# A change to a kernel

A Trainium2 kernel in raw Bass. Each change is traced through the code before it is run; then its result is given, and at the end why.

## The inputs

From the reference program:

~~~python
D_MODEL = 1024
BATCH = 1
SEQ = 512
DEPTH = 1
EPS = 1e-6
CONV_WIDTH = 4
N_BRANCHES = 3
GMLP_WIDTH = D_MODEL
GMLP_GROUPS = 8
GMLP_GROUP_DIM = GMLP_WIDTH // GMLP_GROUPS
GMLP_CHUNK = 128
LRU_WIDTH = D_MODEL
LRU_HEADS = 8
LRU_HEAD_DIM = LRU_WIDTH // LRU_HEADS
LRU_C = 8.0
SSD_WIDTH = D_MODEL
SSD_HEAD_DIM = 64
SSD_HEADS = SSD_WIDTH // SSD_HEAD_DIM
SSD_GROUPS = 4
SSD_HEADS_PER_GROUP = SSD_HEADS // SSD_GROUPS
SSD_STATE = 128
SSD_CHUNK = 128
SSD_CONV_DIM = SSD_WIDTH + 2 * SSD_GROUPS * SSD_STATE
MLP_HIDDEN = 4 * D_MODEL
GMLP_IN = 2 * GMLP_WIDTH
LRU_IN = 2 * LRU_WIDTH
SSD_IN = SSD_WIDTH + SSD_CONV_DIM + SSD_HEADS
GATE_IN = N_BRANCHES * D_MODEL
D_IN = GMLP_IN + LRU_IN + SSD_IN + GATE_IN
SPLIT_POINTS = (GMLP_IN,
                GMLP_IN + LRU_IN,
                GMLP_IN + LRU_IN + SSD_WIDTH,
                GMLP_IN + LRU_IN + SSD_WIDTH + SSD_CONV_DIM,
                GMLP_IN + LRU_IN + SSD_IN)
DEPTH_2 = 2
MEM_LEN = 256
D_FF = 2816
def setup_inputs(seed=0):
    out = dict(first_inputs(seed))
    for name, value in second_inputs(seed + 1).items():
        if name != "x":
            out[name + "_2"] = value
    return out
def setup_inputs(seed=0):
    import zlib
    import numpy as np
    out = dict(_drawn_inputs(seed))
    spreads = {}
    factors = {'lru_b_r': 5.982,
     'lru_b_i': 3.912,
     'ffn1_norm_2': 5.429,
     'mix_norm_2': 3.491,
     'conf_dw_b_2': 6.214,
     'conf_ln_g_2': 36.245,
     'conf_ln_b_2': 36.623,
     'xa_norm_2': 8.0,
     'mem_norm_2': 8.0,
     'ffn2_norm_2': 8.0,
     'final_norm_2': 32.283}
    for name, (base, spread) in spreads.items():
        noise = np.random.default_rng([zlib.crc32(name.encode()), seed]).standard_normal(out[name].shape)
        drawn = base * np.exp(spread * noise) if base else spread * noise
        out[name] = __import__('jax').numpy.asarray(drawn.astype(out[name].dtype))
    for name, factor in factors.items():
        out[name] = (out[name] * factor).astype(out[name].dtype)
    return out
~~~

## The kernel

This version passes the check below. Parts that the changes do not touch are left out, as marked.

~~~python
from contextlib import ExitStack
import numpy as np
import concourse.bass as bass
from concourse import mybir
P = 128
S = 512
D = 1024
KT = D // P
NB = S // P
MEM = 256
EPS = 1e-6
LN_EPS_2 = 1e-5
# ... lines 13 to 19 left out
IDX_SCALE = 0.0625
CONV_TAPS = 31
# ... lines 22 to 37 left out
for _b, _items in enumerate(BATCHES):
    _r = 0
    for _n, _c in _items:
        COL[_n] = _b * P + _r
# ... lines 42 to 48 stand in the diff
for _l in range(2):
    for _i, _n in enumerate(FFN_PARTS):
        PHASES += [(f"f1u{_l}{_i}", _n, 8), (f"f1d{_l}{_i}", 4, _n)]
    PHASES += [(f"kidx{_l}", 1, 8), (f"qidx{_l}", 1, 8), (f"conv{_l}", 5, 8), (f"q{_l}", 2, 8), (f"k{_l}", 2, 8),
               (f"vv{_l}", 2, 8), (f"xk{_l}", 4, 8), (f"xv{_l}", 4, 8),
               (f"mwo{_l}", 4, 8), (f"xq{_l}", 4, 8), (f"xo{_l}", 4, 8)]
    for _i, _n in enumerate(FFN_PARTS):
        PHASES += [(f"f2u{_l}{_i}", _n, 8), (f"f2d{_l}{_i}", 4, _n)]
P0, NPAIR, KTS = {}, {}, {}
_at = 0
for _name, _n, _k in PHASES:
    P0[_name], NPAIR[_name], KTS[_name] = _at, _n, _k
# ... lines 61 to 63 left out
BANK = {}
# ... lines 65 to 80 left out
for _name, _n, _k in PHASES:
    BASE[_name] = tuple(_acc)
    _acc = [a + _n * d for a, d in zip(_acc, INCS[kind(_name)])]
LANDED = []
_slot = [0, 0]
for _name, _n, _k in PHASES:
    for _i in range(_n):
# ... lines 88 to 91 left out
def loop_pairs(eng, name, body, unroll=False, peel=0):
# ... lines 93 to 108 left out
        self.sem, self.name, self.n = sem, name, 0
    def mark(self, *key):
        self.n += 1
        Signal.marks[self.name, key] = self.n
        return 1
    def at(self, *key):
        return Signal.marks.get((self.name, key), 1)
def cut(t, i, n=S):
    if isinstance(i, int):
        return t[:, i * n:(i + 1) * n]
    return t[:, bass.ds(i * n, n)]
def build_program(nc, A, out):
    names = [n for n, _, _ in PHASES]
    last_pair = TOTAL - 1
    with ExitStack() as ctx:
        def sb(name, shape, dt=F32):
            return ctx.enter_context(nc.sbuf_tensor(name, shape, dt))
        def sem(name):
            return ctx.enter_context(nc.semaphore(name))
        def signal(name):
            return Signal(sem(name), name)
        raw = sb("raw", [P, 2, KT, 256])
        w_hi = sb("w_hi", [P, 2, KT, P], F32R)
        w_lo = sb("w_lo", [P, 2, KT, P], F32R)
        xn_hi = sb("xn_hi", [P, KT * S], F32R)
        xn_lo = sb("xn_lo", [P, KT * S], F32R)
# ... lines 135 to 138 left out
        ident, ones, causal, rot, qcausal = (consts[:, i * P:(i + 1) * P] for i in range(5))
# ... lines 140 to 142 left out
        stat = sb("stat", [P, S])
        rstd = sb("rstd", [P, S])
        small = sb("small", [P, 256])
        size = 37 * S + 8
        arena = sb("arena", [P, size])
        def tmp(i, n=S):
            return temps[:, i * S:i * S + n]
        def at(off, *shape):
            n = int(np.prod(shape))
            assert off + n <= size, (off, shape, size)
            v = arena[:, off:off + n]
            if len(shape) == 1:
                return v
            dims = "abcd"[:len(shape)]
            return v.rearrange(f"p ({' '.join(dims)}) -> p {' '.join(dims)}", **dict(zip(dims[:-1], shape[:-1])))
# ... lines 158 to 161 left out
        G = [ctx.enter_context(nc.psum_tensor(f"G{i}", [P, S], F32)) for i in range(4)]
        B = [ctx.enter_context(nc.psum_tensor(f"B{i}", [P, S], F32)) for i in range(4)] + G
        s_load = [sem("s_load0"), sem("s_load1")]
        s_whi, s_wlo = sem("s_weights_hi"), sem("s_weights_lo")
        s_mm, s_free = sem("s_panels_multiplied"), sem("s_pairs_evacuated")
# ... lines 167 to 169 left out
        s_const, s_par, s_gw, s_gb, s_lw, s_sp, s_mem, s_pos, s_out = (sem("s_" + n) for n in (
            "const_in", "params_in", "gmlp_w_in", "gmlp_rows_in", "lru_w_in", "ssd_params_in", "mem_in",
            "pos_in", "out"))
        full = signal("s_bank_full")
        norm_a, norm_v = signal("s_norm_act"), signal("s_norm_vector")
# ... lines 175 to 177 left out
        xbc_v, xbc_a = signal("s_xbc_vector"), signal("s_xbc_act")
        ssd_v, ssd_a = signal("s_ssd_vector"), signal("s_ssd_act")
# ... lines 180 to 189 left out
        T = S
# ... lines 191 to 193 left out
        vt = arena[:, 16 * T:24 * T]
# ... lines 195 to 203 left out
        lru_w = at(8 * T, 2, 8, P)
        xpad = [at(x * T, S + 3) for x in (32, 36)]
# ... lines 206 to 226 stand in the diff
        mem_t = arena[:, 10 * T:14 * T]
        ang = [at((14 + i) * T, T) for i in range(5)]
# ... lines 229 to 347 left out
        def _(sp):
            load_x(sp, 0)
            load_x(sp, 1)
            for name in names:
                def load(i, n, q, landed):
                    if not isinstance(n, int) or n >= 2:
                        sp.wait_ge(s_wlo, 2 * n - 2)
                    for (ks, cs), src in source(name, i):
                        sp.dma_start(raw[:, q, ks, cs], src).then_inc(s_load[q], 16)
# ... lines 357 to 359 left out
                sp.wait_ge(*((turn_v.sem, turn_v.at("out", t, 1)) if t % 2 else (turn_a.sem, turn_a.at("out", t, 1))))
                sp.dma_start(out[0, t * P:(t + 1) * P, :], v_out(t)).then_inc(s_out, 16)
# ... lines 362 to 373 stand in the diff
                pe.matmul(bank[:, :], ident[0:16, hh:hh + 1].to_broadcast([16, P]), acs[0:16, :],
                          start=True, stop=True).then_inc(full.sem, full.mark("row", g, r))
            row(0)
# ... lines 377 to 384 stand in the diff
                         (ssd_v, ("xdt", g, k)), rest_in)
                bank = take(("cb", g), (ssd_v, ("cb", g)), rest_in)
                for c in range(NB):
                    cs = slice(c * P, (c + 1) * P)
# ... lines 389 to 391 left out
                pe.wait_ge(ssd_a.sem, ssd_a.at("b_tok", g))
                pe.wait_ge(ssd_v.sem, ssd_v.at("xdd", g))
# ... lines 394 to 399 left out
                for r in range(4):
# ... lines 401 to 408 left out
                    for c in range(NB):
                        cs = slice(c * P, (c + 1) * P)
# ... lines 411 to 434 left out
                        pe.wait_ge(conv_p.sem, conv_p.at("add", l, adds["conf", CONV_TAPS - 1, k]))
# ... lines 436 to 467 left out
                    pe.wait_ge(dsa_a.sem, dsa_a.at("exp", l, i + 1))
# ... lines 469 to 501 left out
        def _(pe):
# ... lines 503 to 511 left out
            def take(key, until, among=None):
                if among:
                    b = among[banks.get(among, 0) % len(among)]
                    banks[among] = banks.get(among, 0) + 1
                else:
                    b = banks["next"] % banks["count"]
                    banks["next"] += 1
                if banks["until"][b] is not None:
                    s_, k_ = banks["until"][b]
                    pe.wait_ge(s_.sem, s_.at(*k_))
                banks["until"][b] = until
                BANK[key] = b
                return B[b]
            def turn(key, blocks, until, among=None):
                bank, m = take(key, until, among), None
                for o, src in enumerate(blocks):
                    m = pe.transpose(bank[0:src.shape[1], o * P:o * P + src.shape[0]], src,
                                     ident[0:src.shape[0], 0:src.shape[0]])
                m.then_inc(full.sem, full.mark(*key))
# ... lines 531 to 548 left out
            xn, y = (xn_hi, xn_lo), (y_hi, y_lo)
            def gemm(name, first, second=None, width=S, unroll=False, ready=None, after=None):
                loop_pairs(pe, name,
                           lambda i, n, q, landed: pair(name, i, n, q, first, second or first, width, ready, after),
                           unroll=unroll or P0[name] < 2, peel=2 if ready else 0)
# ... lines 554 to 558 left out
            def by_tile(sig, key, panel_=0):
                def ready(k, kt):
                    if k == panel_:
                        pe.wait_ge(sig.sem, sig.at(*key, kt))
                return ready
            def sums_after_first(r):
                return lambda i, k: norm_pe(r) if (i, k) == (0, 0) else None
            def y_ready(base, nk):
                def ready(k, kt):
                    if k == 0:
                        pe.wait_ge(s_yl, base - (nk - 1 - kt))
# ... lines 570 to 573 left out
            for b in range(4):
                n = sum(c for _, c in BATCHES[b])
                turn(("par", b), [prow[0:n, b, :]], (turn_v, ("par", b)))
            pe.wait_ge(norm_v.sem, norm_v.at("xs", 2))
# ... lines 578 to 587 stand in the diff
                    for g in range(0, 8, 4):
                        turn(("w_sp", g), [w_sp[:, g + x, :] for x in range(4)], (gmlp_v, ("w_sp", g)))
                if (i, k) in ((0, 1), (1, 0)):
                    pe.wait_ge(s_free, P0["v"] + 4)
# ... lines 592 to 605 left out
                pe.wait_ge(lru_v.sem, lru_v.at("conv", jj))
# ... lines 607 to 610 left out
            for name, i in SLOTS:
                n = P0[f"{name}{i}"]
                pair(f"{name}{i}", i, n, n % 2, xn, xn if name == "lru" else y, S,
                     by_tile(gmlp_v, ("lo",), 1) if (name, i) == ("ga", 0) else None)
                if (name, i) == ("lru", 0):
                    mix()
                if (name, i) == ("lru", 1):
                    lru_gates(0)
# ... lines 619 to 625 stand in the diff
                    if k == 0 and i + P0[name] > P0[f"xk{l}"]:
                        pe.wait_ge(kv_a.sem, kv_a.at("out", l, x // 2 - 2))
                    else:
                        pe.wait_ge(s_free, n)
                    pe.wait_ge(s_wlo, 2 * n + k + 1)
                for kt in range(4 * (x % 2), 4 * (x % 2) + 4):
                    if x < 2:
                        pe.wait_ge(norm_v.sem, norm_v.at("mem_lo", l, kt))
# ... lines 634 to 636 left out
                if x % 2:
                    m.then_inc(s_mm, 1)
            def panel_of_gb(p):
                i, k = p // 2, p % 2
                n = P0["gb"] + i
                if p == 0:
                    pe.wait_ge(lru_v.sem, lru_v.at("lo", KT - 1))
                if k == 0 and i:
                    pe.wait_ge(s_ao, BASE["gb"][0] + i)
                else:
# ... lines 647 to 653 stand in the diff
                bank = take(("zsum", g), (z_v, ("var", g)))
                for k in range(2):
                    pe.wait_ge(z_a.sem, z_a.at("square", g, k))
                    m = pe.matmul(bank[:, :], ones, tmp(k), start=k == 0, stop=k == 1)
# ... lines 658 to 663 left out
                gemm(f"up{p}", xn, ready=None if p else by_tile(norm_v, ("lo", 1)), after=None if p else sums_after_first(1))
# ... lines 665 to 705 left out
            for l in range(2):
                def ffn(f, r):
                    for part in range(3):
                        first, last = (f, l, part) == ("f1", 0, 0), (f, l, part) == ("f2", 1, 2)
                        gemm(f"{f}u{l}{part}", xn, ready=None if part else by_tile(norm_v, ("lo", 2 if first else r)),
                             after=None if part else both_sums if first else sums_after_first(r))
                        gemm(f"{f}d{l}{part}", y, ready=y_ready(BASE[f"{f}d{l}{part}"][2], FFN_PARTS[part]),
                             after=memory if first else out_first_half if last else None, unroll=first or last)
# ... lines 714 to 717 left out
                for name in MIX:
                    gemm(f"{name}{l}", xn, unroll=True, after=between(name),
                         ready=by_tile(norm_v, ("lo", r + 1)) if name == "kidx" else None)
# ... lines 721 to 724 left out
                        pe.wait_ge(conv_v.sem, conv_v.at("lo", l, 1))
# ... lines 726 to 728 left out
                gemm(f"xq{l}", xn, ready=by_tile(norm_v, ("lo", r + 2)), after=sums_after_first(r + 2))
# ... lines 730 to 733 left out
                gemm(f"xo{l}", y, ready=by_tile(xa_v, ("lo", l)))
                ffn("f2", r + 3)
            bank = take(("norm", 14), (norm_v, ("var", 14)))
            pe.wait_ge(norm_v.sem, norm_v.at("summed", 14, KT - 1))
# ... lines 738 to 741 left out
            pe.wait_ge(norm_a.sem, norm_a.at("gained", KT - 1))
            for t in range(NB):
# ... lines 744 to 763 stand in the diff
                    act.wait_ge(full.sem, full.at("st", g - 1, 1))
                act.activation(b_tok[:, :, :].rearrange("p c n -> p (c n)"), B[BANK.get(("b_tok", g), 0)][:, :], ACT.Copy)\
                   .then_inc(ssd_a.sem, ssd_a.mark("b_tok", g))
                def exponentials(r):
                    act.wait_ge(full.sem, full.at("row", g, r))
                    if 4 * g + r >= 2:
                        act.wait_ge(ssd_v.sem, ssd_v.at("ce", (4 * g + r - 2) // 4, (r - 2) % 4))
                    act.activation(head_exp[r % 2], B[BANK.get(("row", g, r), 0)][:, :], ACT.Exp)\
                       .then_inc(ssd_a.sem, ssd_a.mark("row", g, r))
                exponentials(0)
                for r in range(4):
                    act.wait_ge(ssd_v.sem, ssd_v.at("min", g, r))
# ... lines 776 to 781 left out
        def tap_product(act, l, kind_, t, k):
            if kind_ == "conf":
                src, w, acc = av[k][:, t:t + S], col("conf_dw_2", (l * CONV_TAPS + t) * 2 + k), cv[k]
                act.wait_ge(s_free, P0[f"conv{l}"] + 2)
            else:
                src, w, acc = hc[k][:, t:t + S], col("sc_dw_2", (l * 3 + t) * 2 + k), tmp(2 + k)
# ... lines 788 to 795 left out
                    act.wait_ge(conv_p.sem, conv_p.at("add", l, a - 4))
                ins = act.activation(tap_buffers[a % 4], src, ACT.Copy, scale=w)
            ins.then_inc(conv_a.sem, conv_a.mark("product", l, kind_, t, k))
        def dsa_act(act, l, prep, product):
# ... lines 800 to 802 left out
            def kv_out(p):
# ... lines 804 to 807 left out
                    act.wait_ge(conv_a.sem, conv_a.at("product", l, *products[-1]))
                dst = cut(xk if name[1] == "k" else xvt, 2 * i + k, MEM)
# ... lines 810 to 824 left out
                                   accum_out=p_sums[:, c:c + 1]).then_inc(dsa_a.sem, dsa_a.mark("exp", l, s))
# ... lines 826 to 853 left out
                    act.wait_ge(conv_v.sem, conv_v.at("stat", l, 1))
# ... lines 855 to 885 left out
                                   accum_out=small[:, 154 + s % 2:155 + s % 2]).then_inc(xa_a.sem, xa_a.mark("exp", l, s))
# ... lines 887 to 902 left out
        def _(act):
            chain = [0]
            def link(ins):
                chain[0] += 1
                ins.then_inc(s_act, 1)
                act.wait_ge(s_act, chain[0])
            def prep(n, q, landed, k):
                if isinstance(n, int) and n + 1 > last_pair:
                    return
                act.wait_ge(s_load[1 - q], landed)
                act.wait_ge(s_mm, 2 * n + (k + 1))
                act.activation(w_hi[:, k], raw[:, 1 - q, :, k * P:(k + 1) * P], ACT.Copy).then_inc(s_whi, 1)
            def product(n, k):
                act.wait_ge(s_mm, 2 * n + (k + 1))
            def evacuate(name, store, unroll=False):
                def body(i, n, q, landed):
                    for k in range(2):
                        prep(n, q, landed, k)
                        if k == 0 and (not isinstance(n, int) or n >= 1):
                            act.wait_ge(s_free, n)
                        product(n, k)
                        ins = store(i, k, G[2 * q + k])
                        if k == 1:
                            ins.then_inc(s_free, 1)
                loop_pairs(act, name, body, unroll=unroll)
# ... lines 928 to 960 left out
            def only_prep(name, more=None):
                def body(i, n, q, landed):
                    for k in range(2):
                        prep(n, q, landed, k)
                        if more:
                            more(i, k, n)
                loop_pairs(act, name, body, unroll=bool(more))
# ... lines 968 to 993 left out
            def gained(j):
                act.activation(cut(h_gained, j), cut(h, j), ACT.Copy, scale=col("final_norm_2", j))\
                   .then_inc(norm_a.sem, norm_a.mark("gained", j))
                if j == 5:
                    for t in range(NB):
# ... lines 999 to 1006 stand in the diff
            for b in range(1, 4):
                load_params(act, b)
            act.wait_ge(s_const, 16)
            act.activation(small[:, 228:229], ones[:, 0:1], ACT.Sqrt)
            for t in range(NB):
                act.wait_ge(s_x[t], 16)
                if t >= 2:
                    act.wait_ge(norm_a.sem, norm_a.at("square", 0, t - 2))
# ... lines 1015 to 1023 stand in the diff
            act.activation(xs[:, 3, :], x_in[:, 3, :], ACT.Copy, scale=x_rstd[:, 3:4]).then_inc(norm_a.sem, norm_a.mark("xs", 3))
            act.wait_ge(turn_v.sem, turn_v.at("par", 0))
            for j in range(KT):
# ... lines 1027 to 1033 stand in the diff
                    prep(n, n % 2, LANDED[n + 1], k)
                    if k == 0:
                        act.wait_ge(s_free, n)
                    product(n, k)
# ... lines 1038 to 1055 left out
                act.wait_ge(lru_v.sem, lru_v.at("conv", j - 2) if j >= 2 else lru_v.at("pads"))
# ... lines 1057 to 1100 left out
                       .then_inc(lru_a.sem, lru_a.mark("exp"))
# ... lines 1102 to 1105 left out
            for i in range(NPAIR["xbc"]):
                n = P0["xbc"] + i
                q = n % 2
                for k in range(2):
# ... lines 1110 to 1114 left out
                    act.wait_ge(xbc_v.sem, xbc_v.at("pads") if j < 4 else xbc_v.at("conv", j - 4))
# ... lines 1116 to 1118 left out
                    else:
                        ins.then_inc(xbc_a.sem, xbc_a.mark("x", j))
                for k in range(2):
                    j = 2 * i + k
                    act.wait_ge(xbc_v.sem, xbc_v.at("conv", j))
                    if j == 8:
                        act.wait_ge(lru_v.sem, lru_v.at("lo", KT - 1))
                    act.activation(cut(xbc, j), cacc[k], ACT.Silu).then_inc(xbc_a.sem, xbc_a.mark("silu", j))
# ... lines 1127 to 1133 stand in the diff
                prep(n, n % 2, LANDED[n + 1], k)
                if k == 0:
                    act.wait_ge(s_free, n)
                    product(n, 0)
                    act.activation(tmp(5), G[0][:, :], ACT.Sigmoid, bias=col("b_gate", 8 + i)).then_inc(s_ao, 1)
            ssd_act(act, link, after_panel_of_gb)
            def group_squares(g):
                for k in range(2):
# ... lines 1142 to 1144 left out
                    act.activation(tmp(k), cut(xbc, 2 * g + k), ACT.Square).then_inc(z_a.sem, z_a.mark("square", g, k))
# ... lines 1146 to 1170 left out
                        ins.then_inc(z_a.sem, z_a.mark("silu", 2 * i))
# ... lines 1172 to 1213 left out
            for l in range(2):
# ... lines 1215 to 1228 left out
                for p, (name, i, k) in enumerate(mix):
# ... lines 1230 to 1236 left out
                    if name in ("qidx", "q", "k"):
# ... lines 1238 to 1240 left out
                        dst = cut(qi if name == "qidx" else qkv, 2 * i + k + (4 if name == "k" else 0))
# ... lines 1242 to 1244 left out
                    if p in index_heads:
                        b, heads = index_heads[p]
                        w = (b + 1) * P
                        for x in heads:
# ... lines 1249 to 1251 left out
                            act.activation(relus[x % 2][:, 0:w], B[BANK.get(("idx", l, b, x), 0)][:, 0:w], ACT.Relu,
                                           scale=IDX_SCALE).then_inc(dsa_a.sem, dsa_a.mark("idx", l, b, x))
# ... lines 1254 to 1268 left out
            act.wait_ge(norm_v.sem, norm_v.at("rstd", 14))
            for t in (0, 2):
# ... lines 1271 to 1304 stand in the diff
                return sst[:, :, h0:h0 + 2][:, :, :, None].to_broadcast([P, NB, 2, 64])
            def differences(g, r):
# ... lines 1307 to 1309 left out
                dve.wait_ge(ssd_a.sem, ssd_a.at("row", g, r))
                if hh >= 2:
                    dve.wait_ge(ssd_v.sem, ssd_v.at("m", *before))
                dve.tensor_tensor(d.rearrange("p (c l) -> p c l", c=NB),
                                  B[BANK.get(("row", g, r), 0)][:, :].rearrange("p (c l) -> p c l", c=NB),
                                  sst[:, :, 32 + hh:33 + hh].to_broadcast([P, NB, P]), ALU.subtract)\
                   .then_inc(ssd_v.sem, ssd_v.mark("seg", g, r))
# ... lines 1317 to 1346 left out
                dve.wait_ge(ssd_a.sem, ssd_a.at("ends"))
# ... lines 1348 to 1411 left out
                   .then_inc(conv_v.sem, conv_v.mark("stat", l, 0))
                dve.wait_ge(conv_v.sem, conv_v.at("stat", l, 0))
# ... lines 1414 to 1429 left out
                dve.wait_ge(dsa_a.sem, dsa_a.at("exp", l, 8 * b + HEADS2 - 1))
# ... lines 1431 to 1465 left out
                       .then_inc(conv_v.sem, conv_v.mark("stat", l, 1))
# ... lines 1467 to 1474 left out
                        lo_of(cut(y_lo, k), cv[k], cut(y_hi, k)).then_inc(conv_v.sem, conv_v.mark("lo", l, k))
# ... lines 1476 to 1492 left out
                    dve.wait_ge(xa_a.sem, xa_a.at("exp", l, s))
# ... lines 1494 to 1502 left out
                            .then_inc(xa_v.sem, xa_v.mark("lo", l, 2 * x + d))
        @block.vector
        def _(dve):
            count = {"n": 0, "more": 0}
            def link(ins):
                count["n"] += 1
                ins.then_inc(s_dve, 1)
                dve.wait_ge(s_dve, count["more"] + count["n"])
# ... lines 1511 to 1520 left out
            def prep_lo(n, q, k):
                if isinstance(n, int) and n + 1 > last_pair:
                    return
                dve.wait_ge(s_whi, 2 * n + (k + 3))
                dve.tensor_tensor(w_lo[:, k], raw[:, 1 - q, :, k * P:(k + 1) * P], w_hi[:, k].bitcast(F32), ALU.subtract)\
                   .then_inc(s_wlo, 1)
            def only_prep(name, extra=None):
                def body(i, n, q, landed):
                    for k in range(2):
                        prep_lo(n, q, k)
                        if extra:
                            extra(2 * i + k)
                loop_pairs(dve, name, body, unroll=bool(extra) or P0[name] < 2)
            def product(n, k):
                dve.wait_ge(s_mm, 2 * n + (k + 1))
# ... lines 1536 to 1574 left out
                                             ALU.mult, ALU.subtract).then_inc(norm_v.sem, norm_v.mark("lo", r, j))
# ... lines 1576 to 1650 left out
            def scaled(name, dst, r=None):
                def body(i, n, q, landed):
                    first = r is not None and isinstance(i, int) and i == 0
# ... lines 1654 to 1682 left out
            def both_rstds():
                dve.wait_ge(norm_a.sem, norm_a.at("std", 4))
                link(dve.reciprocal(rstd[:, :], tmp(4)))
# ... lines 1686 to 1704 stand in the diff
                dve.tensor_copy(par[:, b * P:b * P + n], B[BANK.get(("par", b), 0)][:, 0:n])\
                   .then_inc(turn_v.sem, turn_v.mark("par", b))
# ... lines 1707 to 1713 left out
            dve.reciprocal(x_rstd, x_sums).then_inc(norm_v.sem, norm_v.mark("rstd", 0))
            dve.wait_ge(norm_v.sem, norm_v.at("rstd", 0))
# ... lines 1716 to 1730 stand in the diff
                        dve.wait_ge(full.sem, full.at("w_sp", g))
                        dve.tensor_tensor(w_spT[:, g:g + 4, :], B[BANK.get(("w_sp", g), 0)][:, :].rearrange("p (g t) -> p g t", g=4),
                                          causal[:, None, :].to_broadcast([P, 4, P]), ALU.mult)\
                           .then_inc(gmlp_v.sem, gmlp_v.mark("w_sp", g))
                    for q in range(2):
# ... lines 1736 to 1741 stand in the diff
                        for o in range(2):
                            ins = dve.bn_stats(small[:, s0 + 6 * o:s0 + 6 * o + 6], v_tok[:, t, o * S:(o + 1) * S])
# ... lines 1744 to 1762 left out
                        dve.wait_ge(gmlp_v.sem, gmlp_v.at("lo", g - 2))
# ... lines 1764 to 1775 left out
                            .then_inc(gmlp_v.sem, gmlp_v.mark("lo", g - 1))
            def lru_rate():
                dve.wait_ge(lru_a.sem, lru_a.at("exp"))
# ... lines 1779 to 1795 left out
                ins.then_inc(lru_v.sem, lru_v.mark("conv", j))
# ... lines 1797 to 1813 left out
                lo_of(cut(y_lo, j), cut(lru_y, j), cut(y_hi, j)).then_inc(lru_v.sem, lru_v.mark("lo", j))
# ... lines 1815 to 1837 left out
            for i in range(NPAIR["xbc"]):
# ... lines 1839 to 1842 left out
                for k in range(2):
# ... lines 1844 to 1848 left out
                    if i >= 1:
                        dve.wait_ge(xbc_a.sem, xbc_a.at("silu", j - 2))
# ... lines 1851 to 1856 left out
                            link(ins)
                    ins.then_inc(xbc_v.sem, xbc_v.mark("conv", j))
# ... lines 1859 to 1865 stand in the diff
                prep_lo(n, n % 2, k)
                if k == 1:
                    dve.wait_ge(s_free, n)
                    product(n, 1)
# ... lines 1870 to 1876 stand in the diff
            def group_norm(g):
                for k in range(2):
# ... lines 1879 to 1881 left out
                for k in range(2):
                    j = 2 * g + k
                    dve.wait_ge(z_a.sem, z_a.at("hi", j))
                    lo_of(cut(y_lo, j), tmp(4 + k), cut(y_hi, j)).then_inc(z_v.sem, z_v.mark("lo", j))
# ... lines 1886 to 1894 left out
                        dve.wait_ge(z_a.sem, z_a.at("silu", 2 * i))
# ... lines 1896 to 1969 left out
                            dve.wait_ge(norm_v.sem, norm_v.at("xn", 2, KT - 1))
# ... lines 1971 to 2043 left out
            dve.reciprocal(x_rstd, x_sums).then_inc(norm_v.sem, norm_v.mark("rstd", 14))
            dve.wait_ge(norm_v.sem, norm_v.at("rstd", 14))
# ... lines 2046 to 2062 left out
            pool.wait_ge(gmlp_v.sem, gmlp_v.at("lo", 7))
# ... lines 2064 to 2072 left out
                    pool.wait_ge(conv_a.sem, conv_a.at("product", l, kind_, t, k))
                    if t > 1:
                        pool.wait_ge(conv_p.sem, conv_p.at("add", l, adds[kind_, t - 1, k]))
                    pool.tensor_tensor(acc, acc, tap_buffers[a % 4], ALU.add).then_inc(conv_p.sem, conv_p.mark("add", l, a))
                    if (kind_, t, k) == ("short", 2, 1):
                        for x in range(2):
                            pool.wait_ge(conv_p.sem, conv_p.at("add", l, adds["short", 2, x]))
# ... lines 2080 to 2083 left out
    ident = np.eye(P, dtype=np.float32)
    ones = np.ones((P, P), np.float32)
# ... lines 2086 to 2118 left out
~~~

## The check

Each version is built for the chip and then run in the instruction-level simulator with its race detector on. The run must end, and the outputs must be finite and agree with the reference within bounds. A version can fail by a data race, a semaphore race, a deadlock, NaN or inf, wrong values, a read of memory that it has not written, or a refusal by the build. The simulator fills memory that was never written with NaN and refuses most reads of bytes that still belong to an earlier tile.

## Change 1, to the kernel above

~~~diff
--- before.py
+++ after.py
@@ -42,7 +42,7 @@
         _r += _c
     assert _r <= P
 SLOTS = [("lru", 0), ("lru", 1)] + [x for _i in range(6) for x in (("ga", _i), ("lru", _i + 2))] + [("ga", 6), ("ga", 7)]
-PHASES = [("v", 4, 8), ("u", 4, 8)] + [(f"{_n}{_i}", 1, 8) for _n, _i in SLOTS] + [("xbc", 8, 8), ("dt", 1, 8), ("gb", 8, 8),
+PHASES = [("dt", 1, 8), ("v", 4, 8), ("u", 4, 8)] + [(f"{_n}{_i}", 1, 8) for _n, _i in SLOTS] + [("xbc", 8, 8), ("gb", 8, 8),
           ("z", 4, 8), ("cgate", 4, 8), ("cmix", 4, 8), ("wo", 4, 8)]
 for _p in range(4):
     PHASES += [(f"up{_p}", 4, 8), (f"down{_p}", 4, 8)]
@@ -206,21 +206,20 @@
         lt = [at(x * T, T) for x in (24, 25, 22, 23, 26, 27, 28, 29, 12, 13, 14, 15, 30, 31)]
         lru_y = arena[:, 16 * T:24 * T]
         xbc = arena[:, 8 * T:24 * T]
-        sst = at(24 * T, NB, 96)
-        chunk_decay = at(24 * T + 384, NB, 16)
-        acs = at(25 * T, T)
-        pre = [at((26 + i) * T, T) for i in range(11)]
-        stk = pre[0]
+        sst = stat[:, 0:384].rearrange("p (c n) -> p c n", c=NB)
+        chunk_decay = stat[:, 384:448].rearrange("p (c h) -> p c h", c=NB)
+        acs = rstd
+        stk, dt_z, dt_abs, dt_exp, dt_relu, dt_log, dt_a, dt_b = (at((24 + i) * T, T) for i in range(8))
         b_tok = at(26 * T, NB, P)
         xdt = at(27 * T, NB, 256)
         xdd = at(29 * T, NB, 256)
         cb = at(31 * T, NB, P)
         st = at(32 * T, 3, 256)
         c_gate = arena[:, 24 * T:32 * T]
-        head_exp, head_decay = [pre[8], tmp(4)], [pre[9], tmp(2)]
-        head_m, head_ce = [pre[10], tmp(3)], [tmp(0), tmp(1)]
+        head_exp, head_decay = [at(34 * T, T), tmp(4)], [at(35 * T, T), tmp(2)]
+        head_m, head_ce = [at(36 * T, T), tmp(3)], [tmp(0), tmp(1)]
         cpad = [at(26 * T + i * (S + 3), S + 3) for i in range(4)]
-        cacc = [at(31 * T + i * T, T) for i in range(2)]
+        cacc = [at((24 + i) * T, T) for i in range(2)]
         memn = arena[:, 0:8 * MEM]
         sincos = at(4 * T, 2, T)
         mem_in = at(6 * T, 2, D)
@@ -362,12 +361,6 @@
             sp.wait_ge(s_out, 16 * NB)
         def ssd_pe(pe, take, turn, panel_of_gb):
             rows_in, rest_in = (0, 1), (2, 3, 6, 7)
-            pe.wait_ge(ssd_a.sem, ssd_a.at("stk"))
-            turn(("sst",), [stk[:, c * P:(c + 1) * P] for c in range(NB)], (ssd_a, ("sst",)), rest_in)
-            pe.wait_ge(ssd_v.sem, ssd_v.at("ends"))
-            bank = take(("ends",), (ssd_a, ("ends",)), rest_in)
-            pe.matmul(bank[:, 0:64], ones[0:16, :], small[0:16, 32:96], start=True, stop=True)\
-              .then_inc(full.sem, full.mark("ends"))
             def row(hh):
                 g, r = hh // 4, hh % 4
                 bank = take(("row", g, r), (ssd_v, ("seg", g, r)), rows_in)
@@ -377,8 +370,7 @@
             row(1)
             for g in range(4):
                 bt, ct = cut(xbc, 8 + g), cut(xbc, 12 + g)
-                if g == 0:
-                    pe.wait_ge(xbc_a.sem, xbc_a.at("silu", 15))
+                pe.wait_ge(xbc_a.sem, xbc_a.at("silu", 12 + g))
                 turn(("b_tok", g), [bt[:, c * P:(c + 1) * P] for c in range(NB)], (ssd_a, ("b_tok", g)), rest_in)
                 for k in range(2):
                     turn(("x_tok", g, k), [cut(xbc, 2 * g + k)[:, c * P:(c + 1) * P] for c in range(NB)],
@@ -578,10 +570,25 @@
             pe.wait_ge(norm_a.sem, norm_a.at("xs", 3))
             for j in range(KT):
                 turn(("xs", j), [xs[:, t, j * P:(j + 1) * P] for t in range(NB)], (norm_v, ("lo", 0, j)))
+            pe.wait_ge(s_wlo, 2)
+            for kt in range(KT):
+                pe.wait_ge(norm_v.sem, norm_v.at("lo", 0, kt))
+                for t, (a, b) in enumerate(((w_hi, xn_hi), (w_hi, xn_lo), (w_lo, xn_hi))):
+                    m = pe.matmul(G[0][0:16, :], a[:, 1, kt, 0:16], b[:, kt * S:(kt + 1) * S],
+                                  start=(kt == 0 and t == 0), stop=(kt == KT - 1 and t == 2))
+            m.then_inc(s_mm, 2)
             def turn_x(i, k):
                 j = 2 * i + k
                 turn(("x", j), [x_in[:, t, j * P:(j + 1) * P] for t in range(NB)], (turn_v, ("x", j)))
-            gemm("v", xn, unroll=True, ready=by_tile(norm_v, ("lo", 0)), after=turn_x)
+                if (i, k) == (2, 0):
+                    pe.wait_ge(ssd_v.sem, ssd_v.at("ends"))
+                    bank = take(("ends",), (ssd_a, ("ends",)))
+                    pe.matmul(bank[:, 0:64], ones[0:16, :], small[0:16, 32:96], start=True, stop=True)\
+                      .then_inc(full.sem, full.mark("ends"))
+                if (i, k) == (3, 0):
+                    pe.wait_ge(ssd_a.sem, ssd_a.at("stk"))
+                    turn(("sst",), [stk[:, c * P:(c + 1) * P] for c in range(NB)], (ssd_a, ("sst",)))
+            gemm("v", xn, unroll=True, after=turn_x)
             def gmlp_turns(i, k):
                 if (i, k) == (0, 0):
                     pe.wait_ge(s_gw, 16)
@@ -619,7 +626,6 @@
                 if name == "ga" and i < 7:
                     lru_gates(i + 1)
             gemm("xbc", xn, unroll=True)
-            gemm("dt", xn)
             def half_kv(l, x):
                 name, i, k, n = kv_panel(l, x // 2)
                 if x % 2 == 0:
@@ -647,7 +653,7 @@
                     pe.wait_ge(s_free, n)
                 pe.wait_ge(s_wlo, 2 * n + k + 1)
                 panel(k, G[k], *(y if k else xn), KTS["gb"], S).then_inc(s_mm, 1)
-            pe.wait_ge(s_free, P0["dt"])
+            pe.wait_ge(s_free, P0["gb"] - 1)
             ssd_pe(pe, take, turn, panel_of_gb)
             wide(False)
             def group_sums(g):
@@ -744,20 +750,6 @@
                 turn(("out", t, 1), [cut(h_gained, 4 + j)[:, t * P:(t + 1) * P] for j in range(4)],
                      (turn_v if t % 2 else turn_a, ("out", t, 1)), (4, 5, 6, 7))
         def ssd_act(act, link, after_panel_of_gb):
-            act.wait_ge(s_sp, 48)
-            act.activation(small[0:16, 178:179], small[0:16, 177:178], ACT.Exp).then_inc(ssd_a.sem, ssd_a.mark("a"))
-            act.wait_ge(ssd_v.sem, ssd_v.at("z"))
-            link(act.activation(pre[2][0:16, :], pre[1][0:16, :], ACT.Abs))
-            act.activation(pre[3][0:16, :], pre[2][0:16, :], ACT.Exp, scale=-1.0).then_inc(ssd_a.sem, ssd_a.mark("exp"))
-            act.wait_ge(ssd_v.sem, ssd_v.at("to_end"))
-            act.activation(stk[32:48, :], acs[0:16, :], ACT.Copy)
-            act.activation(stk[64:80, :], pre[7][0:16, :], ACT.Exp).then_inc(ssd_a.sem, ssd_a.mark("stk"))
-            act.wait_ge(full.sem, full.at("sst"))
-            act.activation(sst[:, :, :], B[BANK.get(("sst",), 0)][:, :].rearrange("p (c n) -> p c n", c=NB)[:, :, 0:96], ACT.Copy)\
-               .then_inc(ssd_a.sem, ssd_a.mark("sst"))
-            act.wait_ge(full.sem, full.at("ends"))
-            act.activation(chunk_decay[:, :, :].rearrange("p c h -> p (c h)"), B[BANK.get(("ends",), 0)][:, 0:64], ACT.Exp)\
-               .then_inc(ssd_a.sem, ssd_a.mark("ends"))
             for g in range(4):
                 act.wait_ge(full.sem, full.at("b_tok", g))
                 if g:
@@ -999,8 +991,6 @@
                         act.wait_ge(full.sem, full.at("out", t, 0))
                         act.activation(v_out(t)[:, 0:S], B[BANK.get(("out", t, 0), 0)][:, :], ACT.Copy)\
                            .then_inc(turn_a.sem, turn_a.mark("out", t, 0))
-            def gelu(dst):
-                return lambda i, k, bank: act.activation(cut(dst, 2 * i + k), bank[:, :], ACT.Gelu_apprx_tanh)
             load_x(act, 2)
             load_x(act, 3)
             act.dma_start(consts[:, :], A["consts"]).then_inc(s_const, 16)
@@ -1015,9 +1005,10 @@
                 act.activation(temps[:, t % 2 * D:(t % 2 + 1) * D], x_in[:, t, :], ACT.Square, accum_out=x_sums[:, t:t + 1])\
                    .then_inc(norm_a.sem, norm_a.mark("square", 0, t))
                 if t == 0:
-                    for k in range(2):
-                        act.wait_ge(s_load[0], LANDED[0])
-                        act.activation(w_hi[:, k], raw[:, 0, :, k * P:(k + 1) * P], ACT.Copy).then_inc(s_whi, 1)
+                    act.wait_ge(s_load[0], LANDED[0])
+                    act.activation(w_hi[:, 1, :, 0:16], raw[:, 0, :, 0:16], ACT.Copy).then_inc(s_whi, 2)
+            act.wait_ge(s_load[1], LANDED[1])
+            act.activation(w_hi[:, 0], raw[:, 1, :, 0:P], ACT.Copy).then_inc(s_whi, 1)
             act.wait_ge(norm_v.sem, norm_v.at("var", 0))
             act.activation(x_sums, x_sums, ACT.Sqrt).then_inc(norm_a.sem, norm_a.mark("std", 0))
             act.wait_ge(norm_v.sem, norm_v.at("rstd", 0))
@@ -1027,7 +1018,33 @@
                 act.wait_ge(full.sem, full.at("xs", j))
                 act.activation(cut(xn_hi, j), B[BANK.get(("xs", j), 0)][:, :], ACT.Copy, scale=col("norm_mix_g", j))\
                    .then_inc(norm_a.sem, norm_a.mark("hi", 0, j))
-            evacuate("v", gelu(vt), unroll=True)
+            prep(0, 0, LANDED[1], 1)
+            act.wait_ge(ssd_v.sem, ssd_v.at("z"))
+            link(act.activation(dt_abs[0:16, :], dt_z[0:16, :], ACT.Abs))
+            act.activation(dt_exp[0:16, :], dt_abs[0:16, :], ACT.Exp, scale=-1.0).then_inc(ssd_a.sem, ssd_a.mark("exp"))
+            act.wait_ge(s_sp, 32)
+            act.activation(small[0:16, 178:179], small[0:16, 177:178], ACT.Exp).then_inc(ssd_a.sem, ssd_a.mark("a"))
+            for i in range(4):
+                n = P0["v"] + i
+                for k in range(2):
+                    prep(n, n % 2, LANDED[n + 1], k)
+                    if k == 0:
+                        act.wait_ge(s_free, n)
+                    product(n, k)
+                    ins = act.activation(cut(vt, 2 * i + k), G[2 * (n % 2) + k][:, :], ACT.Gelu_apprx_tanh)
+                    if k == 1:
+                        ins.then_inc(s_free, 1)
+                    if (i, k) == (2, 1):
+                        act.wait_ge(ssd_v.sem, ssd_v.at("to_end"))
+                        act.activation(stk[32:48, :], acs[0:16, :], ACT.Copy)
+                        act.activation(stk[64:80, :], dt_b[0:16, :], ACT.Exp).then_inc(ssd_a.sem, ssd_a.mark("stk"))
+                        act.wait_ge(full.sem, full.at("ends"))
+                        act.activation(chunk_decay.rearrange("p c h -> p (c h)"), B[BANK.get(("ends",), 0)][:, 0:64], ACT.Exp)\
+                           .then_inc(ssd_a.sem, ssd_a.mark("ends"))
+                    if (i, k) == (3, 1):
+                        act.wait_ge(full.sem, full.at("sst"))
+                        act.activation(sst, B[BANK.get(("sst",), 0)][:, :].rearrange("p (c n) -> p c n", c=NB)[:, :, 0:96],
+                                       ACT.Copy).then_inc(ssd_a.sem, ssd_a.mark("sst"))
             for i in range(4):
                 n = P0["u"] + i
                 for k in range(2):
@@ -1127,7 +1144,6 @@
                 if i < 4:
                     lru_hi(2 * i)
                     lru_hi(2 * i + 1)
-            only_prep("dt")
             def after_panel_of_gb(p):
                 i, k = p // 2, p % 2
                 n = P0["gb"] + i
@@ -1271,34 +1287,11 @@
                 act.wait_ge(full.sem, full.at("out", t, 1))
                 act.activation(v_out(t)[:, S:2 * S], B[BANK.get(("out", t, 1), 0)][:, :], ACT.Copy, scale=x_rstd[:, t:t + 1])\
                    .then_inc(turn_a.sem, turn_a.mark("out", t, 1))
-        def ssd_dve(dve, link, log1p, after_panel_of_gb):
-            n = P0["dt"]
-            z, relu, e, acc, a, b = (pre[i][0:16, :] for i in (1, 4, 3, 5, 6, 7))
-            link(dve.memset(stk, 0.0))
+        def ssd_dve(dve, link, after_panel_of_gb):
+            dve.wait_ge(xbc_v.sem, xbc_v.at("conv", 15))
             dve.wait_ge(s_sp, 48)
             for r in range(2):
                 link(dve.tensor_copy(small[64 * r:64 * r + 64, 184:192], small[64 * r:64 * r + 64, 200 + r:216:2]))
-            dve.wait_ge(s_free, n)
-            dve.wait_ge(s_mm, 2 * n + 2)
-            dve.tensor_scalar(z, G[2 * (n % 2)][0:16, :], small[0:16, 176:177], None, ALU.add).then_inc(s_free, 1)
-            dve.wait_ge(s_free, n + 1)
-            dve.tensor_scalar(relu, z, 0.0, None, ALU.max).then_inc(ssd_v.sem, ssd_v.mark("z"))
-            dve.wait_ge(ssd_a.sem, ssd_a.at("exp"))
-            log1p(acc, e, a, b)
-            link(dve.scalar_tensor_tensor(stk[0:16, :], acc, 2.0, relu, ALU.mult, ALU.add))
-            link(dve.tensor_scalar(a, stk[0:16, :], small[0:16, 178:179], -1.0, ALU.mult, ALU.mult))
-            for c in range(NB):
-                cs = slice(c * P, (c + 1) * P)
-                ins = dve.tensor_tensor_scan(acs[0:16, cs], ones[0:16, :], a[:, cs], 0.0, ALU.mult, ALU.add)
-            link(ins)
-            ends = acs[0:16, P - 1:S:P]
-            dve.tensor_tensor(small[0:16, 32:96].rearrange("p (c h) -> p c h", c=NB),
-                              ident[0:16, None, 0:16].to_broadcast([16, NB, 16]),
-                              ends[:, :, None].to_broadcast([16, NB, 16]), ALU.mult).then_inc(ssd_v.sem, ssd_v.mark("ends"))
-            for c in range(NB):
-                ins = dve.tensor_scalar(b[:, c * P:(c + 1) * P], acs[0:16, c * P:(c + 1) * P],
-                                        acs[0:16, (c + 1) * P - 1:(c + 1) * P], -1.0, ALU.subtract, ALU.mult)
-            ins.then_inc(ssd_v.sem, ssd_v.mark("to_end"))
             dve.wait_ge(ssd_a.sem, ssd_a.at("sst"))
             def by_head(part, g, k):
                 h0 = part + 4 * g + 2 * k
@@ -1686,19 +1679,24 @@
             def normed_h(j):
                 dve.scalar_tensor_tensor(cut(h, j), cut(h, j), col("final_norm_g", j), stat[:, :], ALU.mult, ALU.mult)\
                    .then_inc(norm_v.sem, norm_v.mark("xn", 2, j))
-            def log1p(dst, e, a, b):
+            def log1p_ratio(e, a, b):
                 link(dve.tensor_scalar(a, e, 2.0, None, ALU.add))
                 link(dve.reciprocal(b, a))
+            def log1p_square(dst, e, a, b):
                 link(dve.tensor_tensor(a, e, b, ALU.mult))
                 link(dve.tensor_tensor(b, a, a, ALU.mult))
                 link(dve.tensor_scalar(dst, b, 1.0 / 17, None, ALU.mult))
-                for d in range(15, 1, -2):
+            def log1p_terms(dst, b, first, last):
+                for d in range(first, last - 1, -2):
                     link(dve.scalar_tensor_tensor(dst, dst, 1.0 / d, b, ALU.add, ALU.mult))
+            def log1p(dst, e, a, b):
+                log1p_ratio(e, a, b)
+                log1p_square(dst, e, a, b)
+                log1p_terms(dst, b, 15, 3)
                 link(dve.scalar_tensor_tensor(dst, dst, 1.0, a, ALU.add, ALU.mult))
-            for k in range(2):
-                dve.wait_ge(s_whi, k + 1)
-                dve.tensor_tensor(w_lo[:, k], raw[:, 0, :, k * P:(k + 1) * P], w_hi[:, k].bitcast(F32), ALU.subtract)\
-                   .then_inc(s_wlo, 1)
+            dve.wait_ge(s_whi, 2)
+            dve.tensor_tensor(w_lo[:, 1, :, 0:16], raw[:, 0, :, 0:16], w_hi[:, 1, :, 0:16].bitcast(F32), ALU.subtract)\
+               .then_inc(s_wlo, 2)
             for b in range(4):
                 n = sum(c for _, c in BATCHES[b])
                 dve.wait_ge(full.sem, full.at("par", b))
@@ -1716,15 +1714,55 @@
             for t in range(3):
                 dve.tensor_scalar(xs[:, t, :], x_in[:, t, :], x_rstd[:, t:t + 1], None, ALU.mult)\
                    .then_inc(norm_v.sem, norm_v.mark("xs", t))
+            prep_lo(0, 0, 0)
             for j in range(KT):
                 dve.wait_ge(norm_a.sem, norm_a.at("hi", 0, j))
                 dve.scalar_tensor_tensor(cut(xn_lo, j), B[BANK.get(("xs", j), 0)][:, :], col("norm_mix_g", j),
                                          cut(xn_hi, j).bitcast(F32), ALU.mult, ALU.subtract)\
                    .then_inc(norm_v.sem, norm_v.mark("lo", 0, j))
+            z, relu, e, acc, a, b = (x[0:16, :] for x in (dt_z, dt_relu, dt_exp, dt_log, dt_a, dt_b))
+            link(dve.memset(stk, 0.0))
+            dve.wait_ge(s_sp, 32)
+            dve.wait_ge(s_mm, 2)
+            dve.tensor_scalar(z, G[0][0:16, :], small[0:16, 176:177], None, ALU.add).then_inc(s_free, 1)
+            dve.wait_ge(s_free, 1)
+            dve.tensor_scalar(relu, z, 0.0, None, ALU.max).then_inc(ssd_v.sem, ssd_v.mark("z"))
+            prep_lo(0, 0, 1)
             def raw_h(j):
                 dve.wait_ge(full.sem, full.at("x", j))
                 dve.tensor_copy(cut(h, j), B[BANK.get(("x", j), 0)][:, :]).then_inc(turn_v.sem, turn_v.mark("x", j))
-            only_prep("v", raw_h)
+            def step_sizes(at_):
+                if at_ == 0:
+                    dve.wait_ge(ssd_a.sem, ssd_a.at("exp"))
+                    log1p_ratio(e, a, b)
+                if at_ == 1:
+                    log1p_square(acc, e, a, b)
+                    log1p_terms(acc, b, 15, 13)
+                if at_ == 2:
+                    log1p_terms(acc, b, 11, 5)
+                if at_ == 3:
+                    log1p_terms(acc, b, 3, 3)
+                    link(dve.scalar_tensor_tensor(acc, acc, 1.0, a, ALU.add, ALU.mult))
+                    link(dve.scalar_tensor_tensor(stk[0:16, :], acc, 2.0, relu, ALU.mult, ALU.add))
+                    dve.wait_ge(ssd_a.sem, ssd_a.at("a"))
+                    link(dve.tensor_scalar(a, stk[0:16, :], small[0:16, 178:179], -1.0, ALU.mult, ALU.mult))
+                if at_ == 4:
+                    for c in range(NB):
+                        cs = slice(c * P, (c + 1) * P)
+                        ins = dve.tensor_tensor_scan(acs[0:16, cs], ones[0:16, :], a[:, cs], 0.0, ALU.mult, ALU.add)
+                    link(ins)
+                    ends = acs[0:16, P - 1:S:P]
+                    dve.tensor_tensor(small[0:16, 32:96].rearrange("p (c h) -> p c h", c=NB),
+                                      ident[0:16, None, 0:16].to_broadcast([16, NB, 16]),
+                                      ends[:, :, None].to_broadcast([16, NB, 16]), ALU.mult).then_inc(ssd_v.sem, ssd_v.mark("ends"))
+                    for c in range(NB):
+                        ins = dve.tensor_scalar(b[:, c * P:(c + 1) * P], acs[0:16, c * P:(c + 1) * P],
+                                                acs[0:16, (c + 1) * P - 1:(c + 1) * P], -1.0, ALU.subtract, ALU.mult)
+                    ins.then_inc(ssd_v.sem, ssd_v.mark("to_end"))
+            def beside_v(p):
+                raw_h(p)
+                step_sizes(p)
+            only_prep("v", beside_v)
             def gmlp_norm(at_):
                 if at_ == 0:
                     for g in range(0, 8, 4):
@@ -1736,6 +1774,7 @@
                         ins = dve.memset(xpad[q][:, 0:3], 0.0)
                     ins.then_inc(lru_v.sem, lru_v.mark("pads"))
                 if at_ == 3:
+                    dve.wait_ge(full.sem, full.at("ends"))
                     dve.wait_ge(gmlp_a.sem, gmlp_a.at("v", 7))
                     for t in range(NB):
                         s0 = 32 + 16 * t
@@ -1859,7 +1898,6 @@
                 if i < 4:
                     lru_lo(2 * i)
                     lru_lo(2 * i + 1)
-            only_prep("dt")
             def after_panel_of_gb(p):
                 i, k = p // 2, p % 2
                 n = P0["gb"] + i
@@ -1870,7 +1908,7 @@
                     dve.wait_ge(s_ao, BASE["gb"][0] + i + 1)
                     link(dve.tensor_tensor(tmp(5), G[1][:, :], tmp(5), ALU.mult))
                     dve.tensor_tensor(cut(merged, i), cut(merged, i), tmp(5), ALU.add).then_inc(s_free, 1)
-            ssd_dve(dve, link, log1p, after_panel_of_gb)
+            ssd_dve(dve, link, after_panel_of_gb)
             def group_rstd(g):
                 dve.wait_ge(full.sem, full.at("zsum", g))
                 scale_by(0, 1.0 / 256, B[BANK.get(("zsum", g), 0)], EPS, z_v, ("var", g), z_a, ("std", g))
~~~

### Trace

1. The diff in its own order.
   - `PHASES`: `dt` moves from just before `gb` to the front.
   - Buffers: `sst` and `chunk_decay` move into `stat`, and `acs` becomes `rstd`. The dt scratch is arena 24T to 32T. `cacc` moves from 31T, 32T to 24T, 25T. The head buffers keep 34T to 36T.
   - `ssd_pe`: the `sst` turn and `ends` matmul leave, and `b_tok` waits on `silu` 12+g.
   - PE: a 16-column dt product goes into `G[0]` with `s_mm` +2. `turn_x` gains `ends` at (2,0) and `sst` at (3,0). `gemm("dt")` leaves, and the wait before `ssd_pe` becomes `P0["gb"] - 1`.
   - ACT: dt work moves beside v, with the first preps rewritten. `s_sp` is waited at 32.
   - DVE: log1p is split, `step_sizes` runs beside v, `gmlp_norm` gains a wait on `ends`, and `only_prep("dt")` leaves.

2. Pair numbers. The old order was v 0-3, u 4-7, slots 8-23, xbc 24-31, dt 32, gb 33. The new order is dt 0, v 1-4, u 5-8, slots 9-24, xbc 25-32, gb 33. From gb on the numbers are the same. Does an odd first pair break a loop? Phase z already starts at 41, so an odd start is already in use. The body of `loop_pairs` is left out.

3. Weight semaphores for pair 0. ACT writes `w_hi[:, 1, :, 0:16]` with `s_whi` 2, then `w_hi[:, 0]` of pair 1 with `s_whi` 3. DVE waits 2, writes `w_lo[:, 1, :, 0:16]` and sets `s_wlo` 2. PE waits 2, reads only slot 1, and ends with `s_mm` 2. `prep_lo(0, 0, 0)` waits 3 and writes slot 0, which dt never reads. `prep(0, 0, LANDED[1], 1)` waits `s_mm >= 2` before it overwrites slot 1 and gives 4. DVE's `prep_lo(0, 0, 1)` waits 4 and follows its own `s_mm` wait. Each slot is protected.

4. Raw slots. Load of pair 2 waits `s_wlo >= 2`, which comes after both readers of `raw[:, 0]`, since DVE waited for ACT's 2. Pair 3 waits 4, after both halves of pair 1 are read. Nothing is overwritten early.

5. `s_free`. DVE evacuates `G[0][0:16]` and gives 1. ACT's first v trip, n = 1, waits `s_free >= 1` before its own increment gives 2. DVE's wait for 1 can therefore be met only by its own increment. A middle trip, n = 3, waits 3, and the last, n = 4, waits 4 and gives 5. u then starts at n = 5. The two incrementing engines alternate in order.

6. Is the dt product ready and legal? The loop waits `lo(0, kt)` before each tile. `lo` of a tile follows `hi`, because DVE waits `norm_a` at `hi`. The product is 16 output rows and 512 fp32 columns, exactly one bank. Start is at kt 0, t 0, and stop at kt 7, t 2. The removed `ready` of v is covered, since all eight `lo` marks were waited.

7. Could the new waits inside v deadlock?
   - At (2,0), PE first issues the turn of x 4, then waits `ssd_v` `ends`. DVE reaches step 4 after `raw_h(4)`, which needs that turn only. Its `prep_lo` at n = 3 waits `s_whi` 9. ACT gives that after `s_mm` 7, the panel PE has already done.
   - At (2,1), ACT frees the pair first, then waits `to_end` (DVE step 4) and `full` `ends`, both reachable.
   - PE at (3,0) waits `stk`, which ACT gives after (2,1). The panels of n = 4 need preps that ACT did before those waits. ACT at (3,1) waits `sst`, already issued at (3,0).
   The chain runs forward.

8. dt arithmetic. `e` is written by ACT before mark `exp`, which step 0 waits. Terms run 15,13, then 11,9,7,5, then 3, the same list as before. Step 3 waits `a` before it reads `small[0:16, 178:179]`. The scan, `ends` and `to_end` follow as before. `stk` is zeroed before its three row blocks are filled, so the transposes see defined bytes. `acs` holds 16 written rows, and PE's `row` reads rows 0:16.

9. `small[0:16, 32:96]` is read by the `ends` matmul, and `gmlp_norm` writes from `s0 = 32 + 16 * t`. The new `dve.wait_ge(full.sem, full.at("ends"))` precedes those writes and closes it.

10. PSUM for ssd. `rest_in` holds banks B2, B3, G2, G3. Pair 31 uses q = 1, so G2 and G3, and `s_free >= 32` means pairs 0 to 31 are evacuated. Pair 32 uses G0 and G1; `panel_of_gb(0)` waits `s_free >= 33`. No open bank is taken.

11. Conv scratch. `cpad` spans 26T to 30T+12, under `b_tok`, `xdt` and `xdd`. ACT writes `b_tok` after its wait for `conv` 15, and DVE starts ssd with `xbc_v.at("conv", 15)`. `cacc` at 24T, 25T lies outside all ssd buffers, so a late Silu read is not overwritten. PE's turn for g waits `silu` 12+g, while it reads 8+g, 12+g and 2g, 2g+1, all earlier on ACT. `lt[0]` and `lt[1]` also sit at 24T, 25T; their last lru readers are left out.

12. `s_sp`. The total is 48, from three transfers of 16, and both early waits ask for 32. If all three were in flight at once, the third's increments could fill 32 before the first two landed; the Trainium skill's DMA page says exactly that about a shared semaphore. The issuing lines are left out, so whether the third is held back cannot be read. DVE still waits 48 before `small[..., 200:216]`, which fits a split between two early transfers and one later. The question stays open.

13. Residence of `stat` and `rstd` from v to ssd. The first norm uses `x_sums` and `x_rstd`, and gmlp statistics lie in `small`. The printed lines show no writer of either between v and ssd. The places of `x_in` and the gmlp buffers against 24T to 32T are left out too.

14. Weighing. Counts, banks, ordering of the new PE, ACT and DVE steps and the dt arithmetic all close. The riskiest new access is the read of `small[0:16, 176:178]` behind `s_sp` at 32. Next come the scratch at 24T to 32T during v and the move of `cacc`. The read of `G[0][0:16]` is closed by `dve.wait_ge(s_mm, 2)`. No printed line shows a fault, so the forecast is a pass, with a semaphore race as the likeliest alternative.

Verdict before the run: it passes the check (chance of passing: 70 in 100).

### Result

The version passed the check. It also gave the right result on a Trainium2 chip.

## Why change 1 passed

A near version failed with a data race:

~~~text
RaceCondition: Single-core race (core 0)
WRITE(arena) without proper synchronization with prior op READ(arena) which is Activation instruction #234, but this WRITE is only synchronized with Activation instructions through #233.
Prior Instruction I-17164 : ACT Activation wait:S[s_xbc_vector]>=16 out=[dt.float32@arena_set+11264:[[18952, 128], [1, 512]]] in=[dt.float32@arena_set+15872:[[18952, 128], [1, 512]], 0, 1, 0] func=ActivationFunctionType.Silu  update:S[s_xbc_act]++1
[cut]
~~~

From that version to this one:

~~~diff
--- before.py
+++ after.py
@@ -220,5 +220,5 @@
         head_m, head_ce = [at(36 * T, T), tmp(3)], [tmp(0), tmp(1)]
         cpad = [at(26 * T + i * (S + 3), S + 3) for i in range(4)]
-        cacc = [at(31 * T + i * T, T) for i in range(2)]
+        cacc = [at((24 + i) * T, T) for i in range(2)]
         memn = arena[:, 0:8 * MEM]
         sincos = at(4 * T, 2, T)
@@ -1289,4 +1289,5 @@
                    .then_inc(turn_a.sem, turn_a.mark("out", t, 1))
         def ssd_dve(dve, link, after_panel_of_gb):
+            dve.wait_ge(xbc_v.sem, xbc_v.at("conv", 15))
             dve.wait_ge(s_sp, 48)
             for r in range(2):
~~~

The easiest break was the convolution scratch. The old code waited `xbc_a.at("silu", 15)` at g = 0 before the first `b_tok` turn, and so before every ssd product of the group loop; only the `sst` turn, the `ends` matmul and `row(0)`, `row(1)` came earlier. The change waits only `silu` 12+g, so group 0's work may start while ACT still has Silu 14 and 15 to read from `cacc`.

In the near version `cacc` stayed at 31T and 32T, under `cb` (31T) and `st` (from 32T). The message names a Silu that reads arena offset 15872 = 31 · 512, which is `cacc[0]`, and writes 11264 = 22 · 512, which is tile 14 of `xbc` from 8T. It says that the write is ordered with Activation instructions only through #233, and this read is #234. The writer is not printed. It is likely DVE's write of `cb`, since DVE's `xbc_a.at("silu", j - 2)` reaches only 13.

Here `cacc = [at((24 + i) * T, T) for i in range(2)]` ends at 26T, where `b_tok` begins. `sst`, `chunk_decay` and `acs` have moved to `stat` and `rstd`, so no ssd write falls on a late Silu's input.

`dve.wait_ge(xbc_v.sem, xbc_v.at("conv", 15))` orders DVE after its last read of `cpad`, which lies under `xdt` and `xdd`. No run tests that line alone.

The rule, two accesses to the same bytes, one of them a write, that nothing orders, comes from the check and the message.

The trace in hindsight. Step 11 decided it: it put `cacc` at 24T and 25T, outside the ssd buffers, beside the weaker `silu` 12+g wait, though step 14 ranked that move behind other risks. One phrase is false. Step 5: "The two incrementing engines alternate in order". In the traced part DVE increments `s_free` once, to 1, and ACT then four times, to 2, 3, 4 and 5.

Step 12's three transfers and their order, step 13's holders of `stat` and `rstd`, and step 11's last readers of `lt[0]` and `lt[1]` rested on left-out lines. The pass shows that the race detector found none of them unordered. The right result on the chip is one observation and does not prove the `s_sp` wait at 32 sound on every run.

To carry over. When a wait for the last of a series is relaxed to one per group, list the scratch that later members of the series still read, and check that no buffer written by the early groups overlaps it, unless another wait orders that write after those reads.
